# A change to a kernel

A Trainium2 kernel in Tile for eight cores. Each change is traced through the code before it is run; then its result is given, and at the end why.

## The inputs

From the reference program:

~~~python
D_MODEL = 1024
BATCH = 1
SEQ = 1024
DEPTH = 1
MIX_WIDTH = D_MODEL
RET_WIDTH = MIX_WIDTH // 2
RET_HEADS = 4
RET_HEAD_DIM = RET_WIDTH // RET_HEADS
SB_WIDTH = MIX_WIDTH - RET_WIDTH
SB_HEADS = 8
SB_HEAD_DIM = SB_WIDTH // SB_HEADS
IN_PROJ_WIDTH = 4 * RET_WIDTH + 3 * SB_WIDTH
RET_CHUNK = 128
SB_BLOCK = 128
ROPE_BASE = 10000.0
N_EXPERTS = 32
TOP_K = 4
D_FF = D_MODEL
SWIGLU_LIMIT = 7.0
SWIGLU_ALPHA = 1.702
MOE_BLOCK = 128
EPS = 1e-6
kernel_name = "hymba_retention_stickbreaking_moe"
_drawn_inputs = setup_float32
def setup_float32(seed: int = 0) -> dict:
    key = jax.random.key(0)
    ks = jax.random.split(key, 16)
    f32 = jnp.float32
    nrm = lambda k, shape, scale: jax.random.normal(k, shape, f32) * scale
    return {
        "x": nrm(ks[0], (BATCH, SEQ, D_MODEL), 1.0),
        "attn_norm_g": 1.0 + nrm(ks[1], (DEPTH, D_MODEL), 0.02),
        "w_in": nrm(ks[2], (DEPTH, D_MODEL, IN_PROJ_WIDTH), D_MODEL ** -0.5),
        "ret_norm_g": 1.0 + nrm(ks[3], (DEPTH, RET_HEADS, RET_HEAD_DIM), 0.02),
        "sb_q_norm_g": 1.0 + nrm(ks[4], (DEPTH, SB_HEAD_DIM), 0.02),
        "sb_k_norm_g": 1.0 + nrm(ks[5], (DEPTH, SB_HEAD_DIM), 0.02),
        "w_out": nrm(ks[6], (DEPTH, MIX_WIDTH, D_MODEL), MIX_WIDTH ** -0.5),
        "ffn_norm_g": 1.0 + nrm(ks[7], (DEPTH, D_MODEL), 0.02),
        "w_router": nrm(ks[8], (DEPTH, D_MODEL, N_EXPERTS), D_MODEL ** -0.5),
        "b_router": nrm(ks[9], (DEPTH, N_EXPERTS), 0.01),
        "w_gate_up": nrm(ks[10], (DEPTH, N_EXPERTS, D_MODEL, 2 * D_FF), D_MODEL ** -0.5),
        "b_gate_up": nrm(ks[11], (DEPTH, N_EXPERTS, 2 * D_FF), 0.02),
        "w_down": nrm(ks[12], (DEPTH, N_EXPERTS, D_FF, D_MODEL), D_FF ** -0.5),
        "b_down": nrm(ks[13], (DEPTH, N_EXPERTS, D_MODEL), 0.02),
    }
def setup_float32(seed=0):
    import zlib
    import numpy as np
    out = dict(_drawn_inputs(seed))
    spreads = {}
    factors = {'sb_q_norm_g': 3.553,
     'sb_k_norm_g': 3.606,
     'b_gate_up': 5.857,
     'b_down': 6.631,
     'ret_norm_g': 3.289,
     'b_router': 3.039}
    for name, (base, spread) in spreads.items():
        noise = np.random.default_rng([zlib.crc32(name.encode()), seed]).standard_normal(out[name].shape)
        drawn = base * np.exp(spread * noise) if base else spread * noise
        out[name] = __import__('jax').numpy.asarray(drawn.astype(out[name].dtype))
    for name, factor in factors.items():
        out[name] = (out[name] * factor).astype(out[name].dtype)
    return out
def setup_inputs():
    return {k: jnp.asarray(v).astype(jnp.bfloat16) for k, v in setup_float32(0).items()}
~~~

## The kernel

This version passes the check below. Parts that the changes do not touch are left out, as marked.

~~~python
import numpy as np
import concourse.bass as bass
import concourse.tile as tile
from concourse import mybir
from concourse.libnrt import PhysicalAddress
from concourse.replica_groups import get_dma_mask_from_physical, logical_to_physical_core_id
F32 = mybir.dt.float32
BF = mybir.dt.bfloat16
I32 = mybir.dt.int32
AF = mybir.ActivationFunctionType
OP = mybir.AluOpType
AX = mybir.AxisListType
GROUPS = [list(range(8))]
EPS = 1e-6
CAP = 144
NB = 8
D = 1024
def input_shard_spec():
    ax = ("core_a", "core_b", "hbm")
    return {
        "x": (None, ax, None),
        "w_gate_up": (None, ax, None, None),
        "b_gate_up": (None, ax, None),
        "w_down": (None, ax, None, None),
    }
def _consts():
# ... lines 27 to 44 left out
    ones = np.ones((128, 128))
# ... lines 46 to 53 left out
    iota1 = np.tile(np.arange(1, CAP + 1, dtype=np.float32)[None, :], (128, 1)).astype(bf)
# ... lines 55 to 61 left out
def kernel(tc, ins, outs):
    nc = tc.nc
    out = outs[0]
    C = {k: nc.inline_tensor(v, name="c_" + k) for k, v in _consts().items()}
    TT = nc.vector.tensor_tensor
    TS = nc.vector.tensor_scalar
    STT = nc.vector.scalar_tensor_tensor
    ACT = nc.scalar.activation
    MM = nc.tensor.matmul
    GT = nc.gpsimd.tensor_tensor
    PSUM = bass.MemoryType.PSUM
    PC = ((0, 256), (256, 512), (768, 256))
    partial = [nc.dram_tensor(f"partial{h}", [1024 + CAP, w], BF) for h, (_, w) in enumerate(PC)]
    xn_all = nc.dram_tensor("xn_all", [1024, D], BF)
    ET = mybir.EngineType
    def after(ins, dep):
        tc.add_manual_dep(ins.ins, dep.ins.name, mybir.DependencyInfo(mybir.DependencyClass.Sync, mybir.DependencyReason.DATA),
                          reason="order")
    def a2a(outt, inn, pattern, kind="rearrange"):
        with tc.collective(replica_groups=GROUPS, shared_outs=[outt], sems=1) as cc:
            (rv,) = cc.sems
            inc = cc.remote_dma_broadcast_einops(outt, inn, remote_sem=rv, **{kind: pattern})
            cc.wait_inc(rv, inc, acquire=[outt])
    from contextlib import ExitStack
    es = ExitStack()
    with es:
        es.enter_context(tc.manual_schedule(engines={ET.PE, ET.Activation, ET.DVE, ET.SP}))
        nc.scalar.preload_act_table_set("natural_log_exp_and_others")
        cst = es.enter_context(tc.tile_pool(name="cst", bufs=1))
        wgu_p = es.enter_context(tc.tile_pool(name="wgu", bufs=2))
        wd_p = es.enter_context(tc.tile_pool(name="wd", bufs=1))
# ... lines 93 to 96 left out
        ap_ = att.enter_context(tc.tile_pool(name="att", bufs=1))
        x_own = ap_.tile([128, D], BF, name="x_own")
        ld(x_own[:], ins["x"][0])
        g1 = ap_.tile([128, D], BF, name="g1")
        lda(g1[:], ins["attn_norm_g"][0:1, :].to_broadcast([128, D]))
        cb = cst.tile([128, 8, 128], BF, name="cb")
        lda(cb[:], C["cb"][:, :, :])
        ident, nge, rlt, ones, nones, bd, psw, mneg = (cb[:, i, :] for i in range(8))
        epst = cst.tile([128, 1], F32, name="epst")
# ... lines 106 to 108 left out
        w_sb = ap_.tile([128, NB, 576], BF, name="w_sb")
# ... lines 110 to 116 left out
        gcol = cst.tile([128, 2], BF, name="gcol")
        ldg(gcol[0:64, 0:1], ins["sb_q_norm_g"].rearrange("a d -> d a"), allow_slow_non_contiguous=True)
        ldg(gcol[64:128, 0:1], ins["sb_k_norm_g"].rearrange("a d -> d a"), allow_slow_non_contiguous=True)
        gcf = cst.tile([128, 1], F32, name="gcf")
        nc.gpsimd.tensor_scalar(gcf[0:64], gcol[0:64, 0:1], 0.125, None, OP.mult)
        nc.gpsimd.tensor_copy(gcf[64:128], gcol[64:128, 0:1])
        cs = ap_.tile([128, 2, 1024], F32, name="cs")
        intra = ap_.tile([128, 128], F32, name="intra")
        dec = ap_.tile([128, 4], F32, name="dec")
        gr = ap_.tile([128, 64], BF, name="gr")
        xTs = [ap_.tile([128, 512], BF, name=f"xTs{i}") for i in range(2)]
        xT = [ap_.tile([128, 8, 4, 128], BF, name=f"xT{i}") for i in range(2)]
        qkT = ap_.tile([128, 1024], BF, name="qkT")
        kT = ap_.tile([64, 1024], BF, name="kT")
        wk_ctx = tc.tile_pool(name="wk", bufs=2)
        wk = wk_ctx.__enter__()
        ps_ctx = tc.tile_pool(name="ps", bufs=1, space=PSUM)
        ps = ps_ctx.__enter__()
        def bank():
            return ps.tile([128, 512], F32, name="A", bufs=4)
        spb = ap_.tile([128, 36, 128], BF, name="spb")
        junk = spb[:, 0:8, :].rearrange("p a b -> p (a b)")
        s1 = ap_.tile([128, 1], F32, name="s1")
# ... lines 140 to 143 left out
        for i in range(2):
            s = slice(i * 512, (i + 1) * 512)
            STT(xno[:, s], x_own[:, s], s1[:], g1[:, s], OP.mult, OP.mult)
            tp = ps.tile([128, 4, 128], BF, name="A", bufs=4)
            for k in range(4):
                nc.tensor.transpose(tp[:, k, :], xno[:, i * 512 + k * 128:i * 512 + (k + 1) * 128], ident)
            nc.scalar.copy(xTs[i][:], tp[:].rearrange("p k t -> p (k t)"))
        def warm(n, bank_):
            for _ in range(n):
                MM(bank_, ident, cb[:, 0:4, :].rearrange("p a b -> p (a b)"), start=True, stop=True)
        wb = ps.tile([128, 512], F32, name="po")
# ... lines 155 to 161 left out
        probe = cst.tile([1, 4], BF, name="probe")
        m0 = nc.gpsimd.tensor_copy(probe[:], xT[1][0:1, 7, 3, 0:4])
        zt = cst.tile([128, 512], BF, name="zt")
        nc.gpsimd.memset(zt[:], 0.0)
        def zero(h, dep=None):
            w = PC[h][1]
            d_ = ld(partial[h][0:1152, :].rearrange("(p a) c -> p a c", p=128), zt[:, 0:w].unsqueeze(1).to_broadcast([128, 9, w]))
            if dep is not None:
                after(d_, dep)
            ld(partial[h][1152:1024 + CAP, :], zt[0:CAP - 128, 0:w])
# ... lines 172 to 179 left out
        fm = [bank() for _ in range(4)] + [ps.tile([128, 512], F32, name="B", bufs=3)] + [ps.tile([128, 512], F32, name="po")]
        def inproj(i, j):
            t, h = divmod(j, 2)
            m = None
            for k in range(4):
                m = MM(fm[j][:], w_sb[:, i * 4 + k, t * 128:(t + 1) * 128], xT[i][:, 4 * h:4 * h + 4, k, :],
                       start=i == 0 and k == 0, stop=i == 1 and k == 3)
            return m
        sb_tmp = {}
        pr_holder = {}
        def qk_sq(h):
            q2 = wk.tile([128, 512], BF, name="ls")
            ACT(q2[:], fm[h][:], AF.Square)
            sb_tmp[h] = q2
        def qk_norm(h):
            s = slice(h * 512, (h + 1) * 512)
            pst = ps.tile([128, 512], F32, name="B", bufs=3)
            MM(pst[:], bd, sb_tmp[h][:], start=True, stop=True)
            rsd = wk.tile([128, 512], F32, name="le")
            ACT(rsd[:], pst[:], AF.Ln, bias=epst[:], scale=1.0 / 64)
            ACT(rsd[:], rsd[:], AF.Exp, scale=-0.5)
            STT(qkT[:, s], fm[h][:], gcf[:], rsd[:], OP.mult, OP.mult)
        def k_down(h):
            s = slice(h * 512, (h + 1) * 512)
            pk = ps.tile([64, 512], F32, name="B", bufs=3)
            MM(pk[:], cb[:, 0, 64:128], qkT[:, s], start=True, stop=True)
            nc.scalar.copy(kT[:, s], pk[:])
            ab = wk.tile([128, 2, 512], BF, name="ab", bufs=4)
            for i in range(2):
                TT(ab[:, i, :], fm[2 + h][:], cs[:, i, s], OP.mult)
            pr_holder[(0, h)] = ab
# ... lines 211 to 224 left out
        wgus, wds = [], []
        def load_wgu(e, pool, dep=None, n=8):
            wgu = pool.tile([128, 8, 2048], BF, name="wgu")
            src = ins["w_gate_up"][0][e].rearrange("(k p) c -> p k c", p=128)
            for k in range(n):
                d_ = ld(wgu[:, k, :], src[:, k, :])
                if dep is not None and k == 0:
                    after(d_, dep)
            wgus.append(wgu)
        def more_wgu(e, ks, dep=None):
            src = ins["w_gate_up"][0][e].rearrange("(k p) c -> p k c", p=128)
            for i, k in enumerate(ks):
                d_ = ld(wgus[e][:, k, :], src[:, k, :])
                if dep is not None and i == 0:
                    after(d_, dep)
        def load_wd(e, pool, dep=None):
            wd = pool.tile([128, 8, D], BF, name="wd")
            src = ins["w_down"][0][e].rearrange("(k p) c -> p k c", p=128)
            for k in range(0, 8, 2):
                d_ = ld(wd[:, k:k + 2, :], src[:, k:k + 2, :])
                if dep is not None and k == 0:
                    after(d_, dep)
            wds.append(wd)
        wo = ap_.tile([128, 8, D], BF, name="wo")
        for k in range(0, 8, 2):
            ld(wo[:, k:k + 2, :], ins["w_out"][0].rearrange("(k p) d -> p k d", p=128)[:, k:k + 2, :])
        g2 = ap_.tile([128, D], BF, name="g2")
        ld(g2[:], ins["ffn_norm_g"][0:1, :].to_broadcast([128, D]))
        g2c = ap_.tile([128, 8], BF, name="g2c")
        ld(g2c[:], ins["ffn_norm_g"][0].rearrange("(k p) -> p k", p=128), allow_slow_non_contiguous=True)
        wrt = ap_.tile([128, 8, 32], BF, name="wrt")
        ld(wrt[:], ins["w_router"][0].rearrange("(k p) e -> p k e", p=128))
        brt = ap_.tile([128, 32], BF, name="brt")
        ld(brt[:], ins["b_router"][0:1, :].to_broadcast([128, 32]))
        bdn = ap_.tile([32, D], BF, name="bdn")
        ld(bdn[:], ins["b_down"][0])
        identf = cst.tile([128, 128], F32, name="identf")
        ld(identf[:], C["identf"][:, :])
        iota1 = cst.tile([128, CAP], BF, name="iota1")
        ld(iota1[:], C["iota1"][:, :])
        tokv = cst.tile([128, 8, 3], BF, name="tokv")
        ld(tokv[:], C["tokv"][:, :, :])
        padr = cst.tile([128, 2], F32, name="padr")
        ld(padr[:, 0:1], C["padrow"][0:128])
        ld(padr[0:CAP - 128, 1:2], C["padrow"][128:CAP])
        bgu = cst.tile([128, 4, 8, 2], BF, name="bgu")
        for e in range(4):
            ld(bgu[:, e], ins["b_gate_up"][0][e].rearrange("(f p t) -> p f t", p=128, t=2), allow_slow_non_contiguous=True)
        load_wgu(0, wgu_p)
        load_wd(0, wd_p)
        bguf = cst.tile([128, 4, 8, 2], F32, name="bguf")
        nc.gpsimd.tensor_copy(bguf[:], bgu[:])
        wrf = ap_.tile([128, 8, 32], F32, name="wrf")
        GT(wrf[:], wrt[:], g2c[:].unsqueeze(2).to_broadcast([128, 8, 32]), OP.mult)
        ret_send = ap_.tile([128, 8, 66], BF, name="ret_send")
        ret_recv = ap_.tile([128, 8, 66], BF, name="ret_recv")
        sb_send = ap_.tile([128, 8, 64], BF, name="sb_send")
        sb_recv = ap_.tile([128, 8, 64], BF, name="sb_recv")
        rT = [ap_.tile([128, 1024], BF, name=f"rT{t}") for t in range(2)]
        vv = ap_.tile([128, 8, 128], BF, name="vv")
        rg = ap_.tile([128, 8, 64], F32, name="rg")
        slg = ap_.tile([128, 8, 64], F32, name="slg")
        kd = ap_.tile([128, 8, 128], BF, name="kd")
        sc = ap_.tile([128, 8, 128], BF, name="sc")
        st = ap_.tile([128, 8, 64], F32, name="st")
        stb = ap_.tile([128, 8, 64], BF, name="stb")
        rss = ap_.tile([128, 8], F32, name="rss")
        dfr, late = [], []
        def rot_mul(t, h):
            s = slice(h * 512, (h + 1) * 512)
            ab = wk.tile([128, 2, 512], BF, name="ab", bufs=4)
            for i in range(2):
                TT(ab[:, i, :], fm[2 + 2 * t + h][:], cs[:, i, s], OP.mult)
            pr_holder[(t, h)] = ab
        def rot_mm(t, h):
            s = slice(h * 512, (h + 1) * 512)
            ab = pr_holder[(t, h)]
            pb = ps.tile([128, 512], F32, name="B", bufs=3)
            MM(pb[:], ident, ab[:, 0, :], start=True, stop=False)
            MM(pb[:], psw, ab[:, 1, :], start=False, stop=True)
            dfr.append(lambda: nc.scalar.copy(rT[t][:, s], pb[:]))
        def vg(b2):
            pv = ps.tile([128, 2, 192], F32, name="B", bufs=3)
            for bb in range(2):
                b = b2 * 2 + bb
                for k in range(8):
                    MM(pv[:, bb, :], xT[k // 4][:, b, k % 4, :], w_sb[:, k, 384:576], start=k == 0, stop=k == 7)
            b = b2 * 2
            dfr.append(lambda: (nc.vector.tensor_copy(vv[:, b:b + 2, :], pv[:, :, 0:128]),
                                nc.scalar.copy(rg[:, b:b + 2, :], pv[:, :, 128:192])))
        def gate0():
            nc.gpsimd.tensor_scalar(slg[:], rg[:], -1.0, 40.0, OP.mult, OP.min)
        def gate():
            ACT(slg[:], slg[:], AF.Exp)
            ACT(slg[:], slg[:], AF.Ln, bias=1.0)
            ACT(slg[:], slg[:], AF.Exp, scale=-1.0)
            GT(rg[:], rg[:], gr[:].unsqueeze(1).to_broadcast([128, 8, 64]), OP.mult)
            GT(slg[:], slg[:], rg[:], OP.mult)
        def kdt():
            tp = ps.tile([128, 8, 128], BF, name="B", bufs=3)
            for b in range(8):
                nc.tensor.transpose(tp[:, b, :], rT[1][:, b * 128:(b + 1) * 128], ident)
            dfr.append(lambda: ACT(kd[:], tp[:], AF.Copy, scale=dec[:, 1:2]))
        def scores(h):
            pb = ps.tile([128, 4, 128], F32, name="B", bufs=3)
            for i in range(4):
                b = slice((h * 4 + i) * 128, (h * 4 + i + 1) * 128)
                MM(pb[:, i, :], rT[1][:, b], rT[0][:, b], start=True, stop=True)
            dfr.append(lambda: TT(sc[:, h * 4:h * 4 + 4, :], pb[:], intra[:].unsqueeze(1).to_broadcast([128, 4, 128]), OP.mult))
        def kvs():
            pb = ps.tile([128, 8, 64], F32, name="B", bufs=3)
            for b in range(7):
                MM(pb[:, b, :], kd[:, b, :], vv[:, b, 0:64], start=True, stop=True)
            def ev():
                nc.vector.tensor_copy(st[:, 1, :], pb[:, 0, :])
                for b in range(1, 7):
                    STT(st[:, b + 1, :], st[:, b, :], dec[:, 2:3], pb[:, b, :], OP.mult, OP.add)
                nc.gpsimd.tensor_copy(stb[:, 1:8, :], st[:, 1:8, :])
            dfr.append(ev)
        def rout():
            pb = ps.tile([128, 8, 64], F32, name="B", bufs=3)
            for b in range(8):
                MM(pb[:, b, :], sc[:, b, :], vv[:, b, 0:64], start=True, stop=b == 0)
                if b:
                    MM(pb[:, b, :], rT[0][:, b * 128:(b + 1) * 128], stb[:, b, :], start=False, stop=True)
            def ev():
                r2 = cs[:, 1, 0:512].rearrange("p (b f) -> p b f", b=8)
                ACT(r2, pb[:], AF.Square, scale=dec[:, 0:1])
                late.append(lambda: ev2(r2))
            def ev2(r2):
                STT(ret_send[:, :, 0:64], pb[:], dec[:, 0:1], slg[:], OP.mult, OP.mult)
                nc.vector.tensor_reduce(rss[:], r2, AX.X, OP.add)
                nc.gpsimd.tensor_copy(ret_send[:, :, 64], rss[:])
                g_ = GT(ret_send[:, :, 65], rss[:], ret_send[:, :, 64], OP.subtract)
                a2a(ret_recv[:], ret_send[:], "R P S F -> S P R F")
                zero(0, g_)
                zero(2)
# ... lines 362 to 365 left out
        NCH = 9
        zs, les, wws = {}, {}, {}
        def zmm(c):
            z = bank()
            for i in range(4):
                q, k = pairs[c * 4 + i]
                MM(z[:, i * 128:(i + 1) * 128], kT[:, k * 128:(k + 1) * 128], qkT[0:64, q * 128:(q + 1) * 128],
                   start=True, stop=q != k)
                if q == k:
                    MM(z[:, i * 128:(i + 1) * 128], ident, mneg, start=False, stop=True)
            zs[c] = z
        def sb1(c):
            z = zs[c]
            zc = wk.tile([128, 512], F32, name="zc")
            TS(zc[:], z[:], 40.0, None, OP.min)
            le = wk.tile([128, 512], F32, name="le")
            ACT(le[:], zc[:], AF.Exp)
            ACT(le[:], le[:], AF.Ln, bias=1.0)
            les[c] = (le, zc)
        def sb2(c):
            z, (le, zc) = zs[c], les[c]
            TT(spb[:, c * 4:c * 4 + 4, :].rearrange("p a b -> p (a b)"), z[:], le[:], OP.max)
            ls = wk.tile([128, 512], BF, name="ls")
            TT(ls[:], zc[:], le[:], OP.subtract)
            les[c] = ls
        def sb2r(c):
            R = bank()
# ... lines 393 to 408 left out
            def acc(a, b, src):
                MM(R[:, a * 128:b * 128], nones, spb[:, src:src + 1, :].to_broadcast([128, b - a, 128]), start=first[0],
                   stop=False, skip_group_check=True)
                first[0] = False
            for o in old:
                acc(*o)
            MM(R[:], nge, spb[:, c * 4:c * 4 + 4, :], start=first[0], stop=False, skip_group_check=True)
            first[0] = False
            for o in new:
                acc(*o)
            MM(R[:], ident, les[c][:], start=False, stop=True, skip_group_check=True)
            zs[c] = R
            zs[c] = R
        def sb2b(c):
            ww = wk.tile([128, 4, 128], BF, name="ww")
            ACT(ww[:].rearrange("p a b -> p (a b)"), zs[c][:], AF.Exp)
            wws[c] = ww
        def sb3(c):
            for i in range(4):
                q, k = pairs[c * 4 + i]
                if k == q:
                    pr_holder[("po", q)] = True
                MM(pr_holder["po"][:, q, :], wws[c][:, i, :], vv[:, k, 64:128], start=k == q, stop=k == 0)
                if k == 0 and q % 2 == 1:
                    dfr.append(lambda q=q: pr_holder.update(snd=nc.vector.tensor_copy(sb_send[:, q - 1:q + 1, :], pr_holder["po"][:, q - 1:q + 1, :])))
        resid = cst.tile([128, D], F32, name="resid")
        xn = cst.tile([128, D], BF, name="xn")
        Wd = cst.tile([128, 8, 4], F32, name="Wd")
        W4 = cst.tile([128, 8, 4], F32, name="W4")
# ... lines 438 to 443 left out
        def own_norm():
            rsq = ap_.tile([128, 4], F32, name="rsq")
            sv_ = ret_recv[:, :, 64:66].rearrange("p (h t) o -> p h t o", t=2)
            nc.vector.tensor_reduce(rsq[:], sv_, AX.XY, OP.add)
            ACT(rsq[:], rsq[:], AF.Ln, bias=epst[:], scale=1.0 / 128)
            ACT(rsq[:], rsq[:], AF.Exp, scale=-0.5)
            TT(rn.rearrange("p h (t f) -> p h t f", t=2), ret_recv[:, :, 0:64].rearrange("p (h t) f -> p h t f", t=2),
               rsq[:].unsqueeze(2).unsqueeze(3).to_broadcast([128, 4, 2, 64]), OP.mult)
        def own_tr():
            tp = ps.tile([128, 4, 128], BF, name="B", bufs=3)
            for h in range(4):
                nc.tensor.transpose(tp[:, h, :], rn[:, h, :], ident)
            nc.vector.tensor_copy(mixT[:, 0:4, :], tp[:])
        def out2(hs, first, last):
            for n in range(2):
                s = slice(n * 512, (n + 1) * 512)
                for h in hs:
                    MM(p2[n][:], mixT[:, h, :], wo[:, h, s], start=False, stop=last and h == hs[-1])
        zmm(0)
        vg(0)
# ... lines 464 to 471 left out
        for c in range(NCH + 3):
# ... lines 473 to 499 left out
            if c >= 3:
                if c == 3:
                    pr_holder["po"] = ps.tile([128, 8, 64], F32, name="po")
# ... lines 503 to 506 left out
        for n in range(2):
            MM(p2[n][:], ident, x_own[:, n * 512:(n + 1) * 512], start=True, stop=False)
        own_tr()
        out2([0, 1, 2, 3], False, False)
        a2a(sb_recv[:], sb_send[:], "R P S F -> S P R F")
        load_wgu(1, wgu_p, pr_holder["snd"], 6)
        wb = ps.tile([128, 512], F32, name="B", bufs=3)
        warm(8, wb[:])
        tp = ps.tile([128, 4, 128], BF, name="B", bufs=3)
        sbv = sb_recv[:].rearrange("p r f -> p (r f)")
        for h in range(4):
            sbt = nc.tensor.transpose(tp[:, h, :], sbv[:, h * 128:(h + 1) * 128], ident)
        nc.vector.tensor_copy(mixT[:, 4:8, :], tp[:])
        out2([4, 5, 6, 7], False, True)
        x2s = resid
        ss2 = ap_.tile([128, 2], F32, name="ss2")
        b0 = ap_.tile([128, 1], F32, name="b0")
        pT = [ps.tile([128, 4, 128], F32, name="A", bufs=4) for _ in range(2)]
        for n in range(2):
            s = slice(n * 512, (n + 1) * 512)
            nc.scalar.copy(x2s[:, s], p2[n][:])
            ACT(jk, x2s[:, s], AF.Square, accum_out=ss2[:, n:n + 1])
            for k in range(4):
                nc.tensor.transpose(pT[n][:, k, :], x2s[:, (n * 4 + k) * 128:(n * 4 + k + 1) * 128], identf[:])
        TT(xg2[:, 0:512], x2s[:, 0:512], g2[:, 0:512], OP.mult)
        TS(b0[:], ss2[:, 0:1], 1.0 / D, EPS, OP.mult, OP.add)
        nc.vector.tensor_copy(x2T[:, 0:4, :], pT[0][:])
        TT(xg2[:, 512:], x2s[:, 512:], g2[:, 512:], OP.mult)
        nc.scalar.copy(x2T[:, 4:8, :], pT[1][:])
        ssq = ap_.tile([128, 1], F32, name="ssq")
        ACT(ssq[:], ss2[:, 1:2], AF.Ln, bias=b0[:], scale=1.0 / D)
        ACT(ssq[:], ssq[:], AF.Exp, scale=-0.5)
        TS(xn[:, 0:512], xg2[:, 0:512], ssq[:], None, OP.mult)
        ACT(xn[:, 512:], xg2[:, 512:], AF.Copy, scale=ssq[:])
        pl = ps.tile([128, 32], F32, name="B", bufs=3)
        for k in range(8):
            MM(pl[:], x2T[:, k, :], wrf[:, k, :], start=k == 0, stop=k == 7)
        lg = ap_.tile([128, 32], F32, name="lg")
        STT(lg[:], pl[:], ssq[:], brt[:], OP.mult, OP.add)
        t8 = ap_.tile([128, 8], F32, name="t8")
        nc.vector.max(t8[:], lg[:])
        nmx = ap_.tile([128, 1], F32, name="nmx")
        TS(nmx[:], t8[:, 0:1], -1.0, None, OP.mult)
        ee = ap_.tile([128, 32], F32, name="ee")
        ACT(ee[:], lg[:], AF.Exp, bias=nmx[:])
        nc.scalar.preload_act_table(AF.Sigmoid)
        ws = ap_.tile([128, 1], F32, name="ws")
        wdv = Wd[:].rearrange("p a b -> p (a b)")
        STT(wdv, lg[:], t8[:, 3:4], ee[:], OP.is_ge, OP.mult, accum_out=ws[:])
        nc.vector.reciprocal(ws[:], ws[:])
        wdone = TS(wdv, wdv, ws[:], None, OP.mult)
        XC = ((0, 320), (320, 1024))
        xa = [xn_all[:, a:b] for a, b in XC]
        with tc.collective(replica_groups=GROUPS, shared_outs=[W4[:], xn_all[:, :]], sems=3) as cc:
            i1 = cc.remote_dma_broadcast_einops(xa[0], xn[:, 0:320], remote_sem=cc.sems[1], repeat="R p c -> S (R p) c", exact_deps=True)
            i0 = cc.remote_dma_broadcast_einops(W4[:], Wd[:], remote_sem=cc.sems[0], rearrange="R p S a -> S p R a")
# ... lines 563 to 567 left out
        pw = ps.tile([32, 128], F32, name="B", bufs=3)
        nc.tensor.transpose(pw[:], wdv, identf[:])
        WTb = ap_.tile([32, 128], BF, name="WTb")
        nc.scalar.copy(WTb[:], pw[:])
        for n in range(2):
            s = slice(n * 512, (n + 1) * 512)
            MM(p2[n][:], WTb[:], bdn[:, s], start=False, stop=True, skip_group_check=True)
            nc.scalar.copy(resid[:, s], p2[n][:])
        mk = cst.tile([128, 8, 4], BF, name="mk")
        TS(mk[:], W4[:], 0.0, None, OP.is_gt)
        pp = ps.tile([128, 8, 4], F32, name="B", bufs=3)
        MM(pp[:], rlt, mk[:], start=True, stop=False)
        for b in range(7):
            MM(pp[:, b + 1:, :], ones, mk[:, b:b + 1, :].to_broadcast([128, 7 - b, 4]), start=False, stop=b == 6)
        wt = cst.tile([128, 4, 8], F32, name="wt")
        nc.vector.tensor_copy(wt[:], W4[:].rearrange("p b e -> p e b"))
        tw = cst.tile([128, 4, 8, 5], BF, name="tw")
        nc.vector.tensor_copy(tw[:, :, :, 0:3], tokv[:].unsqueeze(1).to_broadcast([128, 4, 8, 3]))
        nc.vector.tensor_copy(tw[:, :, :, 3], wt[:])
        TT(tw[:, :, :, 4], wt[:], tw[:, :, :, 3], OP.subtract)
        pm = cst.tile([128, 8, 4], F32, name="pm")
        STT(pm[:], pp[:], 1.0, mk[:], OP.add, OP.mult)
        ps_ctx.__exit__(None, None, None)
        wk_ctx.__exit__(None, None, None)
        att.close()
        wgu2_p = es.enter_context(tc.tile_pool(name="wgu2", bufs=1))
        wd2_p = es.enter_context(tc.tile_pool(name="wd2", bufs=2))
        with tc.tile_pool(name="mo", bufs=2) as mo, tc.tile_pool(name="mo1", bufs=1) as m1, \
                tc.tile_pool(name="ps3", bufs=1, space=PSUM) as ps:
            pgs = [ps.tile([128, 2, CAP], F32, name=f"pg{i}") for i in range(3)]
            yps = [ps.tile([128, 2, CAP], F32, name=f"yp{i}") for i in range(2)]
            for p in pgs + yps:
                nc.scalar.copy(p[:].rearrange("p a b -> p (a b)"), zt[:, 0:2 * CAP])
            MT = ((0, 128), (128, CAP - 128))
            igs, xgs, full = {}, {}, [False]
            si = m1.tile([128, 4, 2, 5], F32, name="si")
            Ss, gis, igd = {}, {}, {}
            def sbuild(e, bs=range(8)):
                if bs[0] == 0:
                    Ss[e] = mo.tile([128, 8, CAP], BF, name="S", bufs=3)
                S = Ss[e]
                for b in bs:
                    TS(S[:, b, :], iota1[:], pm[:, b, e:e + 1], None, OP.is_equal)
            def idx(e):
                S = Ss[e]
                pi2 = ps.tile([128, 2, 5], F32, name="pi")
                pis_ = [pi2[:, 0, :], pi2[:, 1, :]]
                for t, (o, m) in enumerate(MT):
                    pi = pis_[t]
                    for b in range(8):
                        MM(pi[0:m], S[:, b, o:o + m], tw[:, e, b, :], start=b == 0, stop=b == 7)
                for t, (o, m) in enumerate(MT):
                    ig = m1.tile([128, 1], I32, name=f"ig{e}{t}")
                    with nc.allow_low_precision("integer index"):
                        igd[e] = nc.vector.tensor_reduce(ig[0:m], pis_[t][0:m, 0:2], AX.X, OP.add)
                    igs[2 * e + t] = ig
                for t, (o, m) in enumerate(MT):
                    ig = igs[2 * e + t]
                    nc.scalar.copy(si[0:m, e, t, :], pis_[t][0:m])
                    xg = m1.tile([128, D], BF, name=f"xg{e % 2}{t}")
                    gis[e] = nc.gpsimd.indirect_dma_start(xg[0:m], None, xn_all[:, :], bass.IndirectOffsetOnAxis(ap=ig[0:m, 0:1], axis=0))
                    xgs[2 * e + t] = xg
            sbuild(0)
            sbuild(1, range(4))
            idx(0)
            sbuild(1, range(4, 8))
            def dyn(ap, e):
                return ap if full[0] else ap.shape_from_register(sr[e])
            pcnt = ps.tile([128, 4], F32, name="pi")
            for b in range(8):
                MM(pcnt[:], ones, mk[:, b, :], start=b == 0, stop=b == 7)
            cnt = m1.tile([128, 4], I32, name="cnt")
            TS(cnt[:], pcnt[:], float(CAP), 1.0, OP.min, OP.max)
            mxc = m1.tile([128, 1], F32, name="mxc")
            nc.vector.tensor_reduce(mxc[:], pcnt[:], AX.X, OP.max)
            wb = ps.tile([128, 512], F32, name="pt", bufs=2)
            idx(1)
            warm(6, wb[:])
            sbuild(2)
            sbuild(3)
            more = m1.tile([128, 1], F32, name="more")
            TS(more[:], mxc[:], float(CAP), None, OP.is_gt)
            for r in range(2, -(-1024 // CAP)):
                STT(more[:], mxc[:], float(r * CAP), more[:], OP.is_gt, OP.add)
            morei = m1.tile([128, 1], I32, name="morei")
            nc.vector.tensor_copy(morei[:], more[:])
            wv = m1.tile([128, 4, 2], F32, name="wv")
            fi = m1.tile([128, 4, 2, 2], F32, name="fi")
            isx = m1.tile([128, 4, 2], I32, name="isx")
            def scat_idx(es=slice(0, 4)):
                for t, (o, m) in enumerate(MT):
                    p = slice(0, m)
                    nc.gpsimd.tensor_tensor(wv[p, es, t], si[p, es, t, 3], si[p, es, t, 4], OP.add)
                    nc.gpsimd.tensor_tensor(fi[p, es, t, 0], si[p, es, t, 0], si[p, es, t, 1], OP.add)
                    nc.gpsimd.tensor_scalar(fi[p, es, t, 1], si[p, es, t, 2], -1.0, 1.0, OP.mult, OP.add)
                    nc.gpsimd.tensor_scalar(fi[p, es, t, 1], fi[p, es, t, 1], padr[p, t:t + 1], None, OP.mult)
            def scat_int(es=slice(0, 4)):
                for t, (o, m) in enumerate(MT):
                    nc.vector.tensor_tensor(isx[0:m, es, t], fi[0:m, es, t, 0], fi[0:m, es, t, 1], OP.add)
            nreg = [nc.tensor.value_load(cnt[0:1, e:e + 1], min_val=1, max_val=CAP) for e in range(4)]
            sr = [nc.tensor.shape_register(e) for e in range(4)]
            xgT, hT, ybuf, ys = {}, {}, {}, {}
            npg = [0]
            lastsc = []
            def XT(e):
                xgT[e] = mo.tile([128, 8, CAP], BF, name="xgT")
                for t, (o, m) in enumerate(MT):
                    pt = ps.tile([128, 8, 128], BF, name="pt", bufs=2)
                    for k in range(8):
                        nc.tensor.transpose(pt[:, k, 0:m], xgs[2 * e + t][0:m, k * 128:(k + 1) * 128], ident[0:m, 0:m])
                    if t == 0:
                        nc.vector.tensor_copy(xgT[e][:, :, o:o + m], pt[:, :, 0:m])
                    else:
                        nc.scalar.copy(xgT[e][:, :, o:o + m], pt[:, :, 0:m])
                if not full[0]:
                    nc.tensor.move_shape([sr[e]], [[(1, nreg[e])]])
                hT[e] = mo.tile([128, 8, CAP], BF, name="hT")
            def GU(e, f2, fine=False):
                ga = mo.tile([128, 2, CAP], BF, name="ga", bufs=3)
                up = mo.tile([128, 2, CAP], BF, name="up", bufs=2)
                sg = mo.tile([128, 2, CAP], BF, name="sg", bufs=2)
                for i in range(2):
                    f = f2 * 2 + i
                    pg = pgs[npg[0] % 3]
                    npg[0] += 1
                    wv_ = wgus[e][:, :, f * 256:(f + 1) * 256].rearrange("p k (c t) -> p k c t", t=2)
                    for t in range(2):
                        for k in range(8):
                            MM(dyn(pg[:, t, :], e), wv_[:, k, :, t], dyn(xgT[e][:, k, :], e),
                               start=k == 0, stop=k == 7)
                    TS(ga[:, i, :], pg[:, 0, :], bguf[:, e, f, 0:1], 7.0, OP.add, OP.min)
                    ACT(up[:, i, :], pg[:, 1, :], AF.Identity, bias=bguf[:, e, f, 1:2])
                    if fine or i == 1:
                        j = slice(i, i + 1) if fine else slice(0, 2)
                        ACT(sg[:, j], ga[:, j], AF.Sigmoid, scale=1.702)
                        TS(up[:, j], up[:, j], -7.0, 7.0, OP.max, OP.min)
                        STT(ga[:, j], up[:, j], 1.0, ga[:, j], OP.add, OP.mult)
                        TT(hT[e][:, 2 * f2 + j.start:2 * f2 + j.stop, :], ga[:, j], sg[:, j], OP.mult)
            def DN(e, h, d2s=(0, 1), split=8):
                if d2s[0] == 0:
                    ybuf[(e, h)] = mo.tile([128, 4, CAP], BF, name="yTs", bufs=3)
                yTs = ybuf[(e, h)]
                for fs in (range(split), range(split, 8)):
                    for d2 in d2s:
                        yp = yps[d2]
                        for i in range(2):
                            c0 = h * 512 + (d2 * 2 + i) * 128
                            for f in fs:
                                MM(dyn(yp[:, i, :], e), wds[e][:, f, c0:c0 + 128], dyn(hT[e][:, f, :], e),
                                   start=f == 0 and (split == 8 or i == 0), stop=f == 7, skip_group_check=split < 8)
                        if 7 in fs:
                            nc.scalar.copy(yTs[:, 2 * d2:2 * d2 + 2, :], yp[:])
            def YT(e, d0, nd, ps_):
                if d0 == 0:
                    ys[e] = mo.tile([128, 2, D], BF, name="y")
                y = ys[e]
                pt = ps.tile([128, 2, 4, 128], BF, name="pt", bufs=2)
                for t, (o, m) in enumerate(MT):
                    for d in range(nd):
                        h, dd = divmod(d0 + d, 4)
                        nc.tensor.transpose(pt[0:m, t, d, :], ybuf[(e, h)][:, dd, o:o + m], ident)
                cs_ = slice(d0 * 128, (d0 + nd) * 128)
                TS(y[:, 0, cs_], pt[:, 0, 0:nd].rearrange("p a b -> p (a b)"), wv[:, e, 0:1], None, OP.mult)
                m = MT[1][1]
                ACT(y[0:m, 1, cs_], pt[0:m, 1, 0:nd].rearrange("p a b -> p (a b)"), AF.Copy, scale=wv[0:m, e, 1:2])
                for p in ps_:
                    c0, w = PC[p]
                    sc_ = []
                    for t, (o, m) in enumerate(MT):
                        sc_.append(nc.gpsimd.indirect_dma_start(partial[p][:, :], bass.IndirectOffsetOnAxis(ap=isx[0:m, e, t:t + 1], axis=0),
                                                                y[0:m, t, c0:c0 + w], None, compute_op=OP.add))
                    tc.declare_no_dep(sc_[1].ins, sc_[0].ins, reason="one expert's slots go to distinct rows")
                    for x in sc_[:1]:
                        if lastsc and not full[0]:
                            tc.add_manual_dep(x.ins, lastsc[0].ins.name, mybir.DependencyInfo(mybir.DependencyClass.NoSync, mybir.DependencyReason.SCHED_ONLY),
                                              reason="order of the scatters")
                        if not full[0]:
                            lastsc[:] = [sc_[1]]
            more_wgu(1, [7], igd[1])
            load_wd(1, wd2_p)
            load_wgu(2, wgu2_p)
            load_wd(2, wd2_p)
            load_wgu(3, wgu_p)
            load_wd(3, wd_p)
            XT(0)
            GU(0, 0)
            idx(2)
            GU(0, 1)
            idx(3)
            scat_idx()
            GU(0, 2)
            for e in range(2):
                XT(e + 1)
                GU(e, 3)
                GU(e + 1, 0)
                DN(e, 0)
                if e == 0:
                    scat_int()
                DN(e, 1, (0,))
                YT(e, 0, 4, (0,))
                DN(e, 1, (1,))
                GU(e + 1, 1)
                YT(e, 4, 4, (1, 2))
                GU(e + 1, 2)
            tb = wgu_p.tile([128, 8, 2048], BF, name="wgu")
            sl_ = [tb[:, :, q * 256:q * 256 + 256] for q in range(4)]
            ag_ = [tb[:, :, 1024 + q * 256:1280 + q * 256] for q in range(4)]
            rem_ = [a[:, 1:8, :] for a in ag_]
            GU(2, 3)
            XT(3)
            DN(2, 0, split=6)
            DN(2, 1)
            YT(2, 0, 4, (0,))
            GU(3, 0)
            YT(2, 4, 4, (1, 2))
            GU(3, 1)
            GU(3, 2)
            GU(3, 3, fine=True)
            DN(3, 0, split=7)
            YT(3, 0, 2, (0,))
            DN(3, 1, (0,))
            DN(3, 1, (1,))
            YT(3, 2, 4, (1,))
            YT(3, 6, 2, (2,))
            nmore = nc.values_load(morei[0:1, 0:1], min_val=0, max_val=-(-1024 // CAP) - 1)
            full[0] = True
            with tc.If(nmore > 0):
                with tc.For_i(0, nmore, 1):
                    TS(pm[:], pm[:], float(-CAP), None, OP.add)
                    for e in range(4):
                        sbuild(e)
                        idx(e)
                        scat_idx(slice(e, e + 1))
                        scat_int(slice(e, e + 1))
                        load_wgu(e, wgu2_p)
                        wgus[e] = wgus.pop()
                        load_wd(e, wd2_p)
                        wds[e] = wds.pop()
                        XT(e)
                        for f2 in range(4):
                            GU(e, f2)
                        DN(e, 0)
                        YT(e, 0, 4, (0,))
                        DN(e, 1)
                        YT(e, 4, 4, (1, 2))
            QC = [(q * 256, 256) for q in range(4)]
            qsrc = [partial[0][0:1024, :], partial[1][0:1024, 0:256], partial[1][0:1024, 256:512], partial[2][0:1024, :]]
            wb = ps.tile([128, 512], F32, name="pi")
            warm(12, wb[:])
            ov = out[0].rearrange("(r p) c -> p r c", p=128)
            def to_rank0(cc, ps_, early=False):
                for arm in tc.SwitchCoreId([ET.Pool, ET.SP]):
                    r = arm.logical % 8
                    phys = [logical_to_physical_core_id(arm.logical - r + q, arm.node_id_4) for q in range(8)]
                    mask = get_dma_mask_from_physical(phys[r], phys[0])
                    for p in ps_:
                        o, w = QC[p]
                        sem = cc.sems[4 + p]
                        if r == 0:
                            cc.wait_inc(sem, sum(get_dma_mask_from_physical(phys[q], phys[0]).bit_count() for q in range(1, 8)), acquire=[rem_[p]])
                            ld(ov[:, :, o:o + w], ag_[p])
                        else:
                            pa = PhysicalAddress.from_phys(phys[0], node_id=arm.node_id_4)
                            cc.remote_dma(ag_[p][:, r, :], ag_[p][:, 0, :], remote_sem=sem, pid=pa.pnc,
# ... lines 832 to 835 left out
            with tc.collective(replica_groups=GROUPS, shared_outs=sl_ + rem_, sems=10) as cc:
                def send(p):
                    return cc.remote_dma_broadcast_einops(sl_[p], qsrc[p], remote_sem=cc.sems[p], rearrange="R (S p) c -> S p R c",
                                                           local_sem=cc.sems[9])
                def total(p, inc):
                    o, w = QC[p]
                    cc.wait_inc(cc.sems[p], inc, acquire=[sl_[p]])
                    pf = ps.tile([128, 512], F32, name="pt", bufs=2)
                    for r in range(8):
                        MM(pf[:, 0:w], ident, sl_[p][:, r, :], start=r == 0, stop=r == 7)
                    TT(ag_[p][:, 0, :], pf[:, 0:w], resid[:, o:o + w], OP.add)
                incs = [send(0)]
                tc.add_manual_dep(cc.last_trigger.ins, lastsc[0].ins.name, mybir.DependencyInfo(mybir.DependencyClass.NoSync, mybir.DependencyReason.SCHED_ONLY),
# ... lines 849 to 851 left out
                wb = ps.tile([128, 512], F32, name="pi")
                warm(8, wb[:])
                incs.append(send(2))
                to_rank0(cc, [0], True)
# ... lines 856 to 861 left out
~~~

## The check

Each version is built for the chip and then run in the instruction-level simulator with its race detector on. The run must end, and the outputs must be finite and agree with the reference within bounds. A version can fail by a data race, a semaphore race, a deadlock, NaN or inf, wrong values, a read of memory that it has not written, or a refusal by the build. The simulator fills memory that was never written with NaN and refuses most reads of bytes that still belong to an earlier tile. Tile gives a tile its slot at its first write; tiles of one tag take their slots in the order in which the code first writes them, while other ready work may be reordered; a deadlock over slots is found when the kernel is built.

## Change 1, to the kernel above

~~~diff
--- before.py
+++ after.py
@@ -599,15 +599,18 @@
             for p in pgs + yps:
                 nc.scalar.copy(p[:].rearrange("p a b -> p (a b)"), zt[:, 0:2 * CAP])
             MT = ((0, 128), (128, CAP - 128))
-            igs, xgs, full = {}, {}, [False]
+            igs, xgs, full, fwt = {}, {}, [False], {}
             si = m1.tile([128, 4, 2, 5], F32, name="si")
             Ss, gis, igd = {}, {}, {}
             def sbuild(e, bs=range(8)):
                 if bs[0] == 0:
-                    Ss[e] = mo.tile([128, 8, CAP], BF, name="S", bufs=3)
+                    if full[0]:
+                        Ss[e] = mo.tile([128, 2, D], BF, name="y")[:].rearrange("p a b -> p (a b)")[:, 0:8 * CAP].rearrange("p (b c) -> p b c", b=8)
+                    else:
+                        Ss[e] = mo.tile([128, 8, CAP], BF, name="S", bufs=3)
                 S = Ss[e]
                 for b in bs:
-                    TS(S[:, b, :], iota1[:], pm[:, b, e:e + 1], None, OP.is_equal)
+                    TS(S[:, b, :], iota1[:], (pmf if full[0] else pm)[:, b, e:e + 1], None, OP.is_equal)
             def idx(e):
                 S = Ss[e]
                 pi2 = ps.tile([128, 2, 5], F32, name="pi")
@@ -627,30 +630,6 @@
                     xg = m1.tile([128, D], BF, name=f"xg{e % 2}{t}")
                     gis[e] = nc.gpsimd.indirect_dma_start(xg[0:m], None, xn_all[:, :], bass.IndirectOffsetOnAxis(ap=ig[0:m, 0:1], axis=0))
                     xgs[2 * e + t] = xg
-            sbuild(0)
-            sbuild(1, range(4))
-            idx(0)
-            sbuild(1, range(4, 8))
-            def dyn(ap, e):
-                return ap if full[0] else ap.shape_from_register(sr[e])
-            pcnt = ps.tile([128, 4], F32, name="pi")
-            for b in range(8):
-                MM(pcnt[:], ones, mk[:, b, :], start=b == 0, stop=b == 7)
-            cnt = m1.tile([128, 4], I32, name="cnt")
-            TS(cnt[:], pcnt[:], float(CAP), 1.0, OP.min, OP.max)
-            mxc = m1.tile([128, 1], F32, name="mxc")
-            nc.vector.tensor_reduce(mxc[:], pcnt[:], AX.X, OP.max)
-            wb = ps.tile([128, 512], F32, name="pt", bufs=2)
-            idx(1)
-            warm(6, wb[:])
-            sbuild(2)
-            sbuild(3)
-            more = m1.tile([128, 1], F32, name="more")
-            TS(more[:], mxc[:], float(CAP), None, OP.is_gt)
-            for r in range(2, -(-1024 // CAP)):
-                STT(more[:], mxc[:], float(r * CAP), more[:], OP.is_gt, OP.add)
-            morei = m1.tile([128, 1], I32, name="morei")
-            nc.vector.tensor_copy(morei[:], more[:])
             wv = m1.tile([128, 4, 2], F32, name="wv")
             fi = m1.tile([128, 4, 2, 2], F32, name="fi")
             isx = m1.tile([128, 4, 2], I32, name="isx")
@@ -664,8 +643,6 @@
             def scat_int(es=slice(0, 4)):
                 for t, (o, m) in enumerate(MT):
                     nc.vector.tensor_tensor(isx[0:m, es, t], fi[0:m, es, t, 0], fi[0:m, es, t, 1], OP.add)
-            nreg = [nc.tensor.value_load(cnt[0:1, e:e + 1], min_val=1, max_val=CAP) for e in range(4)]
-            sr = [nc.tensor.shape_register(e) for e in range(4)]
             xgT, hT, ybuf, ys = {}, {}, {}, {}
             npg = [0]
             lastsc = []
@@ -690,7 +667,7 @@
                     f = f2 * 2 + i
                     pg = pgs[npg[0] % 3]
                     npg[0] += 1
-                    wv_ = wgus[e][:, :, f * 256:(f + 1) * 256].rearrange("p k (c t) -> p k c t", t=2)
+                    wv_ = (fwt['gu'] if full[0] else wgus[e])[:, :, f * 256:(f + 1) * 256].rearrange("p k (c t) -> p k c t", t=2)
                     for t in range(2):
                         for k in range(8):
                             MM(dyn(pg[:, t, :], e), wv_[:, k, :, t], dyn(xgT[e][:, k, :], e),
@@ -707,13 +684,14 @@
                 if d2s[0] == 0:
                     ybuf[(e, h)] = mo.tile([128, 4, CAP], BF, name="yTs", bufs=3)
                 yTs = ybuf[(e, h)]
+                wd = fwt["d"] if full[0] else wds[e]
                 for fs in (range(split), range(split, 8)):
                     for d2 in d2s:
                         yp = yps[d2]
                         for i in range(2):
                             c0 = h * 512 + (d2 * 2 + i) * 128
                             for f in fs:
-                                MM(dyn(yp[:, i, :], e), wds[e][:, f, c0:c0 + 128], dyn(hT[e][:, f, :], e),
+                                MM(dyn(yp[:, i, :], e), wd[:, f, c0:c0 + 128], dyn(hT[e][:, f, :], e),
                                    start=f == 0 and (split == 8 or i == 0), stop=f == 7, skip_group_check=split < 8)
                         if 7 in fs:
                             nc.scalar.copy(yTs[:, 2 * d2:2 * d2 + 2, :], yp[:])
@@ -743,6 +721,50 @@
                                               reason="order of the scatters")
                         if not full[0]:
                             lastsc[:] = [sc_[1]]
+            def dyn(ap, e):
+                return ap if full[0] else ap.shape_from_register(sr[e])
+            pcnt = ps.tile([128, 4], F32, name="pi")
+            for b in range(8):
+                MM(pcnt[:], ones, mk[:, b, :], start=b == 0, stop=b == 7)
+            sbuild(0, range(4))
+            mxi = m1.tile([128, 1], I32, name="mxi")
+            nc.vector.tensor_reduce(mxi[:], pcnt[:], AX.X, OP.max)
+            sbuild(0, range(4, 8))
+            cnt = m1.tile([128, 4], I32, name="cnt")
+            TS(cnt[:], pcnt[:], float(CAP), 1.0, OP.min, OP.max)
+            mx = nc.values_load(mxi[0:1, 0:1], min_val=0, max_val=1024)
+            with tc.If(mx > CAP):
+                full[0] = True
+                pmf = m1.tile([128, 8, 4], F32, name="pmf")
+                nc.vector.tensor_copy(pmf[:], pm[:])
+                with tc.For_i(0, (mx + (CAP - 1)) // CAP - 1, 1):
+                    TS(pmf[:], pmf[:], float(-CAP), None, OP.add)
+                    for e in range(4):
+                        sbuild(e)
+                        idx(e)
+                        scat_idx(slice(e, e + 1))
+                        scat_int(slice(e, e + 1))
+                        load_wgu(e, wgu2_p)
+                        fwt["gu"] = wgus.pop()
+                        load_wd(e, wd2_p)
+                        fwt["d"] = wds.pop()
+                        XT(e)
+                        for f2 in range(4):
+                            GU(e, f2)
+                        DN(e, 0)
+                        YT(e, 0, 4, (0,))
+                        DN(e, 1)
+                        YT(e, 4, 4, (1, 2))
+                full[0] = False
+            idx(0)
+            sbuild(1)
+            wb = ps.tile([128, 512], F32, name="pt", bufs=2)
+            idx(1)
+            warm(6, wb[:])
+            sbuild(2)
+            sbuild(3)
+            nreg = [nc.tensor.value_load(cnt[0:1, e:e + 1], min_val=1, max_val=CAP) for e in range(4)]
+            sr = [nc.tensor.shape_register(e) for e in range(4)]
             more_wgu(1, [7], igd[1])
             load_wd(1, wd2_p)
             load_wgu(2, wgu2_p)
@@ -789,27 +811,6 @@
             DN(3, 1, (1,))
             YT(3, 2, 4, (1,))
             YT(3, 6, 2, (2,))
-            nmore = nc.values_load(morei[0:1, 0:1], min_val=0, max_val=-(-1024 // CAP) - 1)
-            full[0] = True
-            with tc.If(nmore > 0):
-                with tc.For_i(0, nmore, 1):
-                    TS(pm[:], pm[:], float(-CAP), None, OP.add)
-                    for e in range(4):
-                        sbuild(e)
-                        idx(e)
-                        scat_idx(slice(e, e + 1))
-                        scat_int(slice(e, e + 1))
-                        load_wgu(e, wgu2_p)
-                        wgus[e] = wgus.pop()
-                        load_wd(e, wd2_p)
-                        wds[e] = wds.pop()
-                        XT(e)
-                        for f2 in range(4):
-                            GU(e, f2)
-                        DN(e, 0)
-                        YT(e, 0, 4, (0,))
-                        DN(e, 1)
-                        YT(e, 4, 4, (1, 2))
             QC = [(q * 256, 256) for q in range(4)]
             qsrc = [partial[0][0:1024, :], partial[1][0:1024, 0:256], partial[1][0:1024, 256:512], partial[2][0:1024, :]]
             wb = ps.tile([128, 512], F32, name="pi")
~~~

### Trace

1. The diff, hunk by hunk.
 - `fwt = {}` is added. In full mode `sbuild` binds `Ss[e]` to a view of a `mo` tile of tag "y" (bufs=2) and compares `iota1` with `pmf` instead of `pm`.
 - The early block of `sbuild`, `idx`, counts, `mxc`, `more`, `morei` and `warm` goes away.
 - `nreg` and `sr` move down.
 - `GU` and `DN` take weights from `fwt` in full mode.
 - A new block after `YT` holds `dyn`, `pcnt` (PSUM tag "pi"), `sbuild(0)` in two halves, `mxi`, `cnt`, `tc.If(mx > CAP)` with the overflow loop, then `idx(0)`, `sbuild(1)`, `idx(1)`, `warm`, `sbuild(2)`, `sbuild(3)`, `nreg` and `sr`.
 - The old overflow loop after the main pass goes away.

2. The S view. A "y" tile is [128, 2, 1024] BF, or 2048 elements per partition. The view takes 8*144 = 1152 of them and splits them as b=8, c=144. `S[:, b, o:o+m]` for (0,128) and (128,16) stays inside each row of 144, partition first. All eight blocks b are written by `TS` before `idx(e)` in the loop reads them. The shape closes.

3. The trip count. For mx = 145, (145+143)//144 - 1 = 1. For 288, 431//144 - 1 = 1. For 289, 432//144 - 1 = 2. For 1024, 1167//144 - 1 = 7. The old sum of thresholds at 144, 288, ..., 1008 gives the same numbers. Slot positions in `pm` are 1-based and unmasked entries are 0, so after the first subtraction 145 becomes 1 and 0 becomes -144, which no `iota1` entry equals. `pmf` is copied whole from `pm` before the subtraction, and `pm` stays intact for the later `sbuild(1)` to `sbuild(3)`. The arithmetic closes.

4. New operands. `mxi` is an I32 maximum of F32 counts up to 1024. VectorE computes in fp32 and is exact at that size, as the Trainium skill's VectorE page states for integers below 2^24. `tensor_reduce` reads one PSUM input and writes SBUF, which is legal. The printed `allow_low_precision` guards an add to I32; this one is a maximum and sums nothing. How the builder lowers the division by 144 does not show in these lines, and nothing here rests on it.

5. The weight lists in the loop. Before it, `wgus` holds experts 0 and 1 and `wds` holds expert 0. `load_wgu(e, wgu2_p)` appends a third entry, `pop` takes exactly that one, and `wds` behaves alike. `fwt` is read only while `full[0]` is True. After the loop `load_wd(1)` lands at index 1 and `load_wgu(2)` at index 2. Experts 0 and 1 keep their weights. The lists close.

6. State that returns to the main pass.
 - `igs`, `xgs` and `igd` are rebound by the later `idx(0)` to `idx(3)`.
 - `si` is rewritten by each `idx`.
 - `wv` and `fi` are rewritten by `scat_idx()`, and `isx` by `scat_int()`, for all four experts before the first main `YT`.
 - `xgT`, `hT`, `ybuf` and `ys` are rebound by `XT`, `DN` and `YT`.
 - `npg` advances by 32, which only changes which `pgs` tile comes next. All three were zero-filled.
 - `lastsc` is left empty by the loop, since the append is guarded by `not full[0]`.

7. Is `Ss` also rebound before its next read? The sequence is `sbuild(0, range(4))`, `sbuild(0, range(4, 8))`, the If, then `idx(0)`. The first call runs with `full[0]` False, so `Ss[0]` is a tile of tag "S", and the second fills its blocks 4 to 7. Inside the If, `full[0] = True` and `for e in range(4): sbuild(e)` runs while Python traces the body. That happens once, whatever mx is on the chip. At e = 0, `bs` is `range(8)`, so `bs[0] == 0` and `Ss[0]` becomes the view of a "y" tile.

8. After the loop come `full[0] = False` and `idx(0)`, whose first line is `S = Ss[0]`. No `sbuild(0)` lies between. The matmuls `MM(pi[0:m], S[:, b, o:o + m], tw[:, 0, b, :], ...)` therefore read the loop's "y" view, and the properly built "S" tile is never read. Experts 1, 2 and 3 escape, because `sbuild(1)`, `sbuild(2)` and `sbuild(3)` rebind their entries after the loop. Expert 0 alone is affected.

9. What does that view hold? On a core where no local expert exceeds 144 tokens, the If is skipped, and every writer of that tile is inside it. The "y" tile has then had no write on that core, and its bytes are unwritten or left from earlier tiles of the closed `att` pools. The mean load is 1024*4/32 = 128 per expert. With a spread of roughly ten, a core whose four experts all stay at or below 144 is to be expected among eight. There `idx(0)` reads invalid bytes as the stationary operand.

10. On a core that does overflow, the view holds expert 0's selection with `pmf`, shifted by a multiple of 144. The main pass would then gather overflow tokens again and omit the first 144: finite but wrong.

11. Does the late read jam the slots instead? The loop's first "y" tile stays live until `idx(0)`, holding one of two slots. The tiles after it alternate: `ys[0]` is freed after its scatters, the view for e = 1 is freed after its `idx(1)` matmuls, and then `ys[1]` takes that slot. One free slot carries the chain if slots come from a free pool. With a strict rotation the third "y" tile would wait for a release that follows the loop, and the build would report a deadlock. The free-pool account makes that the less likely first failure.

12. Remaining places. The scatters of the loop and of the main pass add into `partial`, and Tile tracks these accesses; `declare_no_dep` covers only the two halves of one expert. `nreg` reads `cnt` after its `TS`, and `sr` exists before the first non-full `dyn`. PSUM tag "pi" is used in turn by `pcnt` and the `pi2` tiles, with `mxi` and `cnt` reading `pcnt` before the loop.

13. Weighing. The stale `Ss[0]` is certain on every schedule. On a core that skips the If it is a read of a tile that nothing wrote, met at `idx(0)` before any output. Wrong values on overflowing cores come later, at comparison, and a slot deadlock ranks below. The forecast is a refused read of unwritten or foreign bytes.

Verdict before the run: it reads memory that it has not written, or goes out of bounds (chance of passing: 4 in 100).

### Result

The version read memory that it had not written, or went out of bounds.

~~~text
concourse.bass_interp.WorkerFailure: Worker process crashed during simulation: 1 (exit code 1), 3 (exit code 1), 5 (exit code 1), 6 (exit code 1), 8 (exit code 1)
Worker 1 raised RuntimeError: Attempt to read data for sbuf tensor y_1024 (id: 127) accessed memory that's potentially conflicting with
- wrt_292 (line 255, id: 36)
(The other workers' errors are in this exception's `raised`, and on stderr.)
~~~

## Trying a fix

Steps 8 and 9 found this fault. Worker 1 reads `y_1024`, the loop's view left in `Ss[0]`, over bytes of `wrt_292` (line 255), an `ap_` tile from `att`. The "S" tile must be bound again before `idx(0)`; saving it keeps the early `sbuild(0)` in place.

~~~diff
--- before.py
+++ after.py
@@ -734,4 +734,5 @@
             TS(cnt[:], pcnt[:], float(CAP), 1.0, OP.min, OP.max)
             mx = nc.values_load(mxi[0:1, 0:1], min_val=0, max_val=1024)
+            s0 = Ss[0]
             with tc.If(mx > CAP):
                 full[0] = True
@@ -757,4 +758,5 @@
                         YT(e, 4, 4, (1, 2))
                 full[0] = False
+                Ss[0] = s0
             idx(0)
             sbuild(1)
~~~

`idx(0)` now reads the tile whose eight blocks were written from `pm` before the If, on every core. That tile holds one of three "S" slots across the If, which the loop does not use, and `sbuild(3)` takes a slot after `idx(0)`. Both "y" slots come free within the loop. What remains is risk in the moved control flow: the division in the loop bound, and waits first met inside the If. Neither has a visible fault, so passing is likelier. Chance of passing: 77 in 100.

The patched version passed the check.

The run confirms that `idx(0)` can read the saved tile and that the build finds no slot deadlock; the patched version was not run on a chip. The patch cures the fault by a Python rebinding that adds no instruction: `idx(0)` now depends on the early writes of `sbuild(0)` in place of the loop's. It gives up nothing of the change: `sbuild(0)` stays ahead of the If. The build accepts the loop bound, and the check found no fault in the waits that the forecast feared; the printed result does not show whether any core entered the loop. The printed lines show no other place to mend.

## Why change 1 failed

The rule comes from the check: most reads of bytes that still belong to an earlier tile are refused, this one among them. A runtime If skips instructions on a core, but not the Python bindings made while its body was traced. Before the change the overflow loop stood after the main pass, so no later line read its entry of `Ss`. By the code a chip would be harmed too: expert 0's indices would come from stale bytes, or on an overflowing core from the shifted `pmf` (not run).

The trace in hindsight. Steps 7 to 9 decided it, and they hold: the rebinding at trace time, no `sbuild(0)` before `idx(0)`, and a tile unwritten on cores that skip the If. The trip counts recount to 1, 1, 2 and 7, the view to 1152 of 2048 elements, and `npg` to 32 steps (4 experts, 4 `GU` calls, 2 each). Step 9 gave no count of cores below the limit, only the estimate that there would be one; five failing workers fit it. Step 11's doubt is settled: the build finished and found no slot deadlock in the failing version, and in the patched version the late read of the "y" view is gone. Step 10 is too broad, and its wrong values were not run. Its account of overflow tokens gathered again holds where expert 0 still has tokens in the last pass of the loop; where another expert alone has them, the view selects no token of expert 0, and the main pass would omit them all. Step 4 left the lowering of the division open; the patched version keeps that line and passed.

To carry over. When a block of helper calls moves ahead of code that shares their Python dictionaries, list every entry the block rebinds, and check that each is bound again before its next read. A runtime If that is skipped on a core does not undo a binding made while its body was traced.
